# Expert loop: hand-over of the transposed-row copies between ScalarE and VectorE, and VectorE gating work sized by the item's token count

A Trainium2 kernel in raw Bass, reviewed for correctness before it was run.

## The reference

~~~python
import math
import jax, jax.numpy as jnp
from jax import lax
import numpy as np
D_MODEL = 1024
BATCH = 1
SEQ = 1024
DEPTH = 1
CHUNK = 64
Q_BLOCK = 128
HEAD_DIM = 64
SB_HEADS = 8
SW_HEADS = 8
SW_KV_HEADS = 2
SW_GROUP = SW_HEADS // SW_KV_HEADS
SB_WIDTH = SB_HEADS * HEAD_DIM
SW_WIDTH = SW_HEADS * HEAD_DIM
SW_KV_WIDTH = SW_KV_HEADS * HEAD_DIM
MIX_WIDTH = SB_WIDTH + SW_WIDTH
IN_WIDTH = 3 * SB_WIDTH + SW_WIDTH + 2 * SW_KV_WIDTH
IN_SPLITS = [SB_WIDTH, 2 * SB_WIDTH, 3 * SB_WIDTH, 3 * SB_WIDTH + SW_WIDTH,
             3 * SB_WIDTH + SW_WIDTH + SW_KV_WIDTH]
WINDOW = 128
WINDOW_CHUNKS = WINDOW // CHUNK
KV_SPAN = 2 * Q_BLOCK
N_BUCKETS = 32
MAX_DISTANCE = 128
N_EXPERTS = 32
TOP_K = 4
D_FF = 1024
SWIGLU_LIMIT = 7.0
SWIGLU_ALPHA = 1.702
MOE_BLOCK = 128
RMS_EPS = 1e-5
kernel_name = "hybrid_stickbreak_swa_sinks_moe_block"
def rms_norm(x, g):
    xf = x.astype(jnp.float32)
    y = xf * lax.rsqrt(jnp.mean(xf * xf, axis=-1, keepdims=True) + RMS_EPS)
    return (y * g.astype(jnp.float32)).astype(x.dtype)
def t5_bucket(rel):
    nb = N_BUCKETS // 2
    max_exact = nb // 2
    bucket = jnp.where(rel > 0, nb, 0)
    n = jnp.abs(rel)
    nf = jnp.maximum(n, 1).astype(jnp.float32)
    large = max_exact + (jnp.log(nf / max_exact) / math.log(MAX_DISTANCE / max_exact)
                         * (nb - max_exact)).astype(jnp.int32)
    large = jnp.minimum(large, nb - 1)
    return bucket + jnp.where(n < max_exact, n, large)
def stick_breaking_attention(q, k, v):
    S = q.shape[1]
    scale = HEAD_DIM ** -0.5
    outs = []
    for blk in range(S // Q_BLOCK):
        start = blk * Q_BLOCK
        end = start + Q_BLOCK
        kb, vb = k[:, :end], v[:, :end]
        z = jnp.einsum('bqhd,bkhd->bhqk', q[:, start:end], kb,
                       preferred_element_type=jnp.float32) * scale
        q_pos = start + jnp.arange(Q_BLOCK)
        k_pos = jnp.arange(end)
        strict = k_pos[None, :] < q_pos[:, None]
        log_1m = jnp.where(strict, jax.nn.log_sigmoid(-z), 0.0)
        between = lax.cumsum(log_1m, axis=3, reverse=True) - log_1m
        w = jnp.where(strict, jnp.exp(jax.nn.log_sigmoid(z) + between), 0.0)
        outs.append(jnp.einsum('bhqk,bkhd->bqhd', w.astype(v.dtype), vb))
    return jnp.concatenate(outs, axis=1)
def sliding_window_attention(q, k, v, rel_bias, sinks):
    B, S = q.shape[:2]
    nb = S // Q_BLOCK
    scale = HEAD_DIM ** -0.5
    qb = q.reshape(B, nb, Q_BLOCK, SW_KV_HEADS, SW_GROUP, HEAD_DIM)
    def band(t):
        tp = jnp.pad(t, ((0, 0), (Q_BLOCK, 0), (0, 0), (0, 0)))
        tp = tp.reshape(B, nb + 1, Q_BLOCK, SW_KV_HEADS, HEAD_DIM)
        return jnp.concatenate([tp[:, :-1], tp[:, 1:]], axis=2)
    kb, vb = band(k), band(v)
    s = jnp.einsum('bnqhgd,bnkhd->bnhgqk', qb, kb,
                   preferred_element_type=jnp.float32) * scale
    s = s + rel_bias.reshape(SW_KV_HEADS, SW_GROUP, Q_BLOCK, KV_SPAN)
    qi = jnp.arange(Q_BLOCK)
    kj = jnp.arange(KV_SPAN) - Q_BLOCK
    dchunk = qi[:, None] // CHUNK - kj[None, :] // CHUNK
    band_mask = (dchunk >= 0) & (dchunk <= WINDOW_CHUNKS)
    k_valid = (jnp.arange(nb)[:, None] * Q_BLOCK + kj[None, :]) >= 0
    mask = band_mask[None] & k_valid[:, None, :]
    s = jnp.where(mask[None, :, None, None], s, -jnp.inf)
    sink = jnp.broadcast_to(sinks.astype(jnp.float32).reshape(1, 1, SW_KV_HEADS, SW_GROUP, 1, 1),
                            s.shape[:-1] + (1,))
    p = jax.nn.softmax(jnp.concatenate([s, sink], axis=-1), axis=-1)[..., :-1]
    o = jnp.einsum('bnhgqk,bnkhd->bnqhgd', p.astype(v.dtype), vb)
    return o.reshape(B, S, SW_WIDTH)
def moe_ffn(h, w_router, b_router, w_gate_up, b_gate_up, w_down, b_down):
    B, S, D = h.shape
    T = B * S
    xt = h.reshape(T, D)
    logits = jnp.matmul(xt, w_router, preferred_element_type=jnp.float32) + b_router.astype(jnp.float32)
    top_val, top_idx = lax.top_k(logits, TOP_K)
    gates = jax.nn.softmax(top_val, axis=-1)
    A = T * TOP_K
    flat_e = top_idx.reshape(A)
    order = jnp.argsort(flat_e)
    sorted_e = flat_e[order]
    counts = jnp.bincount(flat_e, length=N_EXPERTS)
    padded = (counts + MOE_BLOCK - 1) // MOE_BLOCK * MOE_BLOCK
    start = jnp.cumsum(counts) - counts
    pend = jnp.cumsum(padded)
    pstart = pend - padded
    dest = pstart[sorted_e] + jnp.arange(A) - start[sorted_e]
    P = A + N_EXPERTS * MOE_BLOCK
    n_blocks = P // MOE_BLOCK
    xs = jnp.zeros((P, D), h.dtype).at[dest].set(xt[order // TOP_K])
    block_e = jnp.searchsorted(pend, jnp.arange(n_blocks) * MOE_BLOCK, side='right')
    block_e = jnp.minimum(block_e, N_EXPERTS - 1).astype(jnp.int32)
    def expert_block(args):
        xb, e = args
        gu = xb @ w_gate_up[e] + b_gate_up[e]
        gate = jnp.minimum(gu[:, :D_FF], SWIGLU_LIMIT)
        up = jnp.clip(gu[:, D_FF:], -SWIGLU_LIMIT, SWIGLU_LIMIT)
        act = (up + 1.0) * (gate * jax.nn.sigmoid(SWIGLU_ALPHA * gate))
        return act @ w_down[e] + b_down[e]
    ys = lax.map(expert_block, (xs.reshape(n_blocks, MOE_BLOCK, D), block_e)).reshape(P, D)
    y_assign = jnp.zeros((A, D), h.dtype).at[order].set(ys[dest])
    out = jnp.einsum('tkd,tk->td', y_assign.reshape(T, TOP_K, D), gates.astype(h.dtype))
    return out.reshape(B, S, D)
def setup_inputs(seed: int = 0) -> dict:
    key = jax.random.key(seed)
    ks = jax.random.split(key, 20)
    f32 = jnp.float32
    n = lambda k, shape, s: (jax.random.normal(k, shape, f32) * s)
    return {
        "x": n(ks[0], (BATCH, SEQ, D_MODEL), 1.0),
        "attn_norm": 1.0 + n(ks[1], (DEPTH, D_MODEL), 0.05),
        "w_in": n(ks[2], (DEPTH, D_MODEL, IN_WIDTH), D_MODEL ** -0.5),
        "b_in": n(ks[3], (DEPTH, IN_WIDTH), 0.02),
        "sb_out_norm": 1.0 + n(ks[4], (DEPTH, SB_WIDTH), 0.05),
        "sw_out_norm": 1.0 + n(ks[5], (DEPTH, SW_WIDTH), 0.05),
        "sinks": n(ks[6], (DEPTH, SW_HEADS), 0.5),
        "rel_bias_table": n(ks[7], (N_BUCKETS, SW_HEADS), 0.5),
        "w_out": n(ks[8], (DEPTH, MIX_WIDTH, D_MODEL), MIX_WIDTH ** -0.5),
        "b_out": n(ks[9], (DEPTH, D_MODEL), 0.02),
        "ffn_norm": 1.0 + n(ks[10], (DEPTH, D_MODEL), 0.05),
        "w_router": n(ks[11], (DEPTH, D_MODEL, N_EXPERTS), D_MODEL ** -0.5),
        "b_router": n(ks[12], (DEPTH, N_EXPERTS), 0.01),
        "w_gate_up": n(ks[13], (DEPTH, N_EXPERTS, D_MODEL, 2 * D_FF), D_MODEL ** -0.5),
        "b_gate_up": n(ks[14], (DEPTH, N_EXPERTS, 2 * D_FF), 0.02),
        "w_down": n(ks[15], (DEPTH, N_EXPERTS, D_FF, D_MODEL), D_FF ** -0.5),
        "b_down": n(ks[16], (DEPTH, N_EXPERTS, D_MODEL), 0.02),
        "final_norm": 1.0 + n(ks[17], (D_MODEL,), 0.05),
    }
def reference(x, attn_norm, w_in, b_in, sb_out_norm, sw_out_norm, sinks, rel_bias_table,
              w_out, b_out, ffn_norm, w_router, b_router, w_gate_up, b_gate_up, w_down, b_down,
              final_norm):
    B, S, _ = x.shape
    qi = jnp.arange(Q_BLOCK)
    kj = jnp.arange(KV_SPAN) - Q_BLOCK
    buckets = t5_bucket(kj[None, :] - qi[:, None])
    rel_bias = jnp.transpose(rel_bias_table.astype(jnp.float32)[buckets], (2, 0, 1))
    for l in range(DEPTH):
        h = rms_norm(x, attn_norm[l])
        proj = h @ w_in[l] + b_in[l]
        sb_q, sb_k, sb_v, sw_q, sw_k, sw_v = jnp.split(proj, IN_SPLITS, axis=-1)
        sb = stick_breaking_attention(sb_q.reshape(B, S, SB_HEADS, HEAD_DIM),
                                      sb_k.reshape(B, S, SB_HEADS, HEAD_DIM),
                                      sb_v.reshape(B, S, SB_HEADS, HEAD_DIM)).reshape(B, S, SB_WIDTH)
        sw = sliding_window_attention(sw_q.reshape(B, S, SW_HEADS, HEAD_DIM),
                                      sw_k.reshape(B, S, SW_KV_HEADS, HEAD_DIM),
                                      sw_v.reshape(B, S, SW_KV_HEADS, HEAD_DIM),
                                      rel_bias, sinks[l])
        mixed = jnp.concatenate([rms_norm(sb, sb_out_norm[l]), rms_norm(sw, sw_out_norm[l])], axis=-1)
        x = x + mixed @ w_out[l] + b_out[l]
        x = x + moe_ffn(rms_norm(x, ffn_norm[l]), w_router[l], b_router[l],
                        w_gate_up[l], b_gate_up[l], w_down[l], b_down[l])
    return rms_norm(x, final_norm)
_drawn_inputs = setup_inputs
def setup_inputs(seed=0):
    import zlib
    import numpy as np
    out = dict(_drawn_inputs(seed))
    spreads = {}
    factors = {'sinks': 6.489, 'b_gate_up': 6.841, 'b_down': 7.836}
    for name, (base, spread) in spreads.items():
        noise = np.random.default_rng([zlib.crc32(name.encode()), seed]).standard_normal(out[name].shape)
        drawn = base * np.exp(spread * noise) if base else spread * noise
        out[name] = __import__('jax').numpy.asarray(drawn.astype(out[name].dtype))
    for name, factor in factors.items():
        out[name] = (out[name] * factor).astype(out[name].dtype)
    return out
~~~

## The kernel before

This version passed the check below.

Parts that the change does not touch are left out, as marked.

~~~python
from contextlib import ExitStack
import numpy as np
import concourse.bass as bass
from concourse import mybir
ALU = mybir.AluOpType
ACT = mybir.ActivationFunctionType
AX = mybir.AxisListType
F32 = mybir.dt.float32
F32R = mybir.dt.float32r
BF16 = mybir.dt.bfloat16
I32 = mybir.dt.int32
U32 = mybir.dt.uint32
P = 128
D = 1024
S = 1024
KT = D // P
NT = S // P
HD = 64
NH = 8
FF = 1024
FT = FF // P
NE = 32
TOPK = 4
ITEM = 256
MAX_ITEMS = NE + S * TOPK // ITEM
NEG = -1.0e30
EPS = 1e-5
N_BUCKETS, MAX_DISTANCE = 32, 128
SPAN = 2 * P
REL = 384
LIMIT, ALPHA = 7.0, 1.702
LN_EXP_TABLES = 6
QK_CHUNKS, V_CHUNKS = 13, 5
CHUNKS = QK_CHUNKS + V_CHUNKS
W_SLOTS = 8
GU_SLOTS, DN_SLOTS = FT, FT // 2
C_ID, C_CAUSAL, C_TRI, C_IOTA = 0, P, 2 * P, 3 * P
C_TOK_HI = C_IOTA + ITEM
C_TOK_LO = C_TOK_HI + NT
C_PAD_ROW = C_TOK_LO + NT
C_HALF = C_PAD_ROW + 2
C_ITEM_NO = C_HALF + 1
N_OVER = MAX_ITEMS - NE
C_CODE = C_ITEM_NO + N_OVER
C_OVER = C_CODE + 3 * NE
C_MUL = C_OVER + 3 * P
C_PART = C_MUL + 3
CONST_COLS = C_PART + 3
PARTS = (4, 2, 1)
def program(nc, x, attn_norm, w_in, b_in, sb_out_norm, sw_out_norm, sinks, rel_bias_table, w_out, b_out,
# ... lines 51 to 56 left out
    h2_dram = nc.dram_tensor("h2_rows", [S, D], F32).ap()
    acc_dram = nc.dram_tensor("residual_rows", [S + ITEM, D], F32).ap()
    rel_dram = nc.dram_tensor("rel_rows", [P, NH, REL], F32).ap()
    with ExitStack() as ctx:
        base = 16512
        KB = 1024
        def at(name, shape, dtype, offset):
            return nc.alloc_sbuf_tensor_at(name, shape, dtype, offset=base + offset)
        def sem(name):
            return ctx.enter_context(nc.semaphore(name))
# ... lines 67 to 99 left out
        R, M, W, X, Y, Z, V = (18 * KB, 114 * KB, 146 * KB, 178 * KB, 186 * KB, 194 * KB, 202 * KB)
# ... lines 101 to 139 left out
        GT = at("GT", [NE, S], F32, Y + 4 * KB)
# ... lines 141 to 166 left out
        bank = ctx.enter_context(nc.psum_tensor("bank", [P, 8, 512], F32))
# ... lines 168 to 226 left out
        NU = len(units)
# ... lines 228 to 275 left out
        def _(sp):
# ... lines 277 to 364 left out
            def refill(i, e):
                for j in range(GU_SLOTS):
                    sp.wait_ge(gu_ready, FT * i + (j + 1 - FT))
                    load_gu(e, j)
                for j in range(DN_SLOTS):
                    sp.wait_ge(dn_used, FT * i + (2 * j + 2 - FT))
                    load_dn(e, j)
            with sp.Fori(1, NE) as i:
# ... lines 373 to 375 left out
            with sp.If(n_items > NE):
                with sp.Fori(NE, n_items) as i:
                    e = sp.value_load(item_tab[0:1, bass.ds(i, 1)], min_val=0, max_val=NE - 1)
                    refill(i, e)
            sp.wait_ge(dn_used, FT * n_items)
            sp.dma_start(final_bc[:], final_norm.rearrange("(a d) -> a d", a=1).to_broadcast([P, D])).then_inc(d_tail, 16)
            sp.wait_ge(d_scatter, 32 * n_items + 32)
            for t in range(NT):
                if t >= 2:
# ... lines 385 to 394 left out
        def _(pool):
            pool.wait_ge(d_const, 16)
            def rstd(ready, n, done, dst, src):
                pool.wait_ge(ready, n)
                pool.tensor_tensor(dst, src, cst[:, C_HALF:C_HALF + 1], ALU.pow).then_inc(done, 1)
            for t in range(NT):
                rstd(var_done, t + 1, rstd_done, col(16 + t), col(8 + t))
# ... lines 402 to 415 left out
            for k in range(2):
                pool.memset(y_sb[:, k], 0.0).then_inc(y_ready, 1)
            pool.wait_ge(y_ready, 2)
            for k in range(2):
                pool.dma_start(acc_dram[S + k * P:S + (k + 1) * P, :], y_sb[:, k]).then_inc(d_scatter, 16)
            pool.wait_ge(d_scatter, 32)
            pool.wait_ge(d_h2, 16 * NT)
            for k in range(2):
                pool.wait_ge(d_acc[k], 16 * (NT // 2))
            pool.wait_ge(tables_ready, 1)
            def count_only(k, done):
                pool.dma_start(tick[0:1, k], constants[0:1, 0:16]).then_inc(done, 16)
            def gather(n_tok):
                def rows(k):
                    pool.indirect_dma_start(xg[:, k], None, h2_dram,
                                            bass.IndirectOffsetOnAxis(ap=gather_idx[:, k:k + 1].bitcast(U32), axis=0)
                                            ).then_inc(d_gather, 16)
                rows(0)
                with pool.If(n_tok > P):
# ... lines 435 to 438 left out
            def add_rows(k, parts):
                pool.indirect_dma_start(acc_dram.rearrange("r (q d) -> (r q) d", q=parts), bass.IndirectOffsetOnAxis(
                    ap=scat_idx[:, k:k + 1].bitcast(U32), axis=0), y_sb[:, k, 0:D // parts], None,
                    compute_op=ALU.add).then_inc(d_scatter, 16)
            def tokens_of(n):
                return pool.value_load(item_tab[0:1, bass.ds(n + MAX_ITEMS, 1)], min_val=0, max_val=ITEM)
# ... lines 445 to 448 left out
            with pool.Fori(0, n_items) as i:
                n_tok, n_next = tokens_of(i), tokens_of(i + 1)
                pool.wait_ge(slots_ready, i + 2)
                pool.wait_ge(xgT_psum, 16 * i + 16)
                pool.sem_inc(pool_passed, 1)
                gather(n_next)
                pool.wait_ge(y_ready, 2 * i + 4)
                pool.sem_inc(pool_passed, 1)
                add_rows(0, 1)
# ... lines 458 to 469 left out
                pool.nop()
                pool.wait_ge(d_scatter, 32 * i + 64)
            for t in range(NT):
                rstd(fin_var, t + 1, fin_rstd, col(64 + t), col(56 + t))
            pool.wait_ge(d_gather, 32 * n_items + 32)
        @block.tensor
        def _(pe):
# ... lines 477 to 583 left out
            pe.wait_ge(d_wo, 32)
            pe.wait_ge(wt_done, len(groups))
            def project(t):
                if t >= 2:
# ... lines 588 to 630 left out
            def slots(n, e):
                pe.wait_ge(sel_ready, n + 1)
                for k in range(2):
                    for t in range(NT):
                        mm = pe.matmul(bank[:, 7, 8 * k:8 * k + 6], sel[:, t, P * k:P * k + P],
                                       route[:, t, bass.ds(e, 1), :].rearrange("p a b -> p (a b)"),
                                       start=(t == 0), stop=(t == NT - 1))
                mm.then_inc(slots_psum, 1)
            def turn_group(b, halves):
                for kk in range(2):
                    for a in range(halves):
                        k = 2 * b + kk
                        pe.transpose(bank[:, b, ITEM * kk + P * a:ITEM * kk + P * a + P],
                                     xg[:, a, P * k:P * k + P], ident).then_inc(xgT_psum, 2 // halves)
            def turn_rows(groups, n_tok_next):
                with pe.If(n_tok_next > P):
                    for b in groups:
# ... lines 648 to 652 left out
            def hidden(i, n):
                for j in range(FT):
                    pe.wait_ge(d_gu[j], 32 * i + 32)
                    if j >= 4:
                        pe.wait_ge(act_ready, FT * i + (j - 3))
                    for half in range(2):
                        for k in range(KT):
# ... lines 660 to 662 left out
                    if j == 2:
                        pe.wait_ge(y_ready, 2 * i + 2)
                        slots_next()
            def down(i, js, parts):
                for j in js:
                    pe.wait_ge(act_ready, FT * i + j + 1)
                    if j % 2 == 0:
                        pe.wait_ge(d_dn[j // 2], 16 * i + 16)
                    pe.wait_ge(split_ready, FT * i + j + 1)
                    w = dn_w[:, j // 2, j % 2, :]
                    w_h, w_l = w_high[:, j % 4], w_low[j % 4 // 2][:, j % 2]
# ... lines 674 to 689 left out
            def item(i, n, parts, n_next):
                hidden(i, n)
                pe.wait_ge(d_gather, 32 * i + 64)
                pe.wait_ge(act_ready, FT * i + FT - 1)
                turn_rows(range(3), n_next)
                pe.wait_ge(slots_ready, i + 2)
                down(i, range(2), parts)
                pe.wait_ge(act_ready, FT * i + FT)
                turn_rows([3], n_next)
                down(i, range(2, FT), parts)
            def tokens_of(n):
                return pe.value_load(item_tab[0:1, bass.ds(n + MAX_ITEMS, 1)], min_val=0, max_val=ITEM)
            pe.wait_ge(tables_ready, 1)
            slots(0, 0)
            pe.wait_ge(d_gather, 32)
            turn_rows(range(4), tokens_of(0))
            pe.wait_ge(tables_ready, 2)
            n_items = pe.value_load(item_tab[0:1, 3 * MAX_ITEMS:3 * MAX_ITEMS + 1], min_val=NE, max_val=MAX_ITEMS - 1)
            with pe.Fori(0, n_items) as i:
                e_next = pe.value_load(item_tab[0:1, bass.ds(i + 1, 1)], min_val=0, max_val=NE - 1)
                n_tok, n_next = tokens_of(i), tokens_of(i + 1)
                pe.wait_ge(xgT_ready, 4 * i + 4)
                def slots_next():
                    slots(i + 1, e_next)
                with pe.If(n_tok > 192):
                    item(i, 256, 1, n_next)
                with pe.Else():
                    with pe.If(n_tok > 160):
                        item(i, 192, 2, n_next)
                    with pe.Else():
                        with pe.If(n_tok > 128):
                            item(i, 160, 4, n_next)
                        with pe.Else():
                            item(i, 128, 0, n_next)
                        pe.nop()
                    pe.nop()
                pe.nop()
            pe.wait_ge(d_tail, 16)
            for t in range(NT):
                if t == 0:
                    pe.wait_ge(y_ready, 2 * n_items + 2)
                if t >= 2:
                    pe.wait_ge(fin_sum, t - 1)
# ... lines 733 to 737 left out
        def _(act):
# ... lines 739 to 746 left out
            def square(t):
                act.wait_ge(d_x[t % 3], 16 * (t // 3 + 1))
                chain(act.activation(junk[:], xt[:, t % 3], ACT.Square, accum_out=col(t)))
                act.sem_inc(ssq_done, 1)
            square(0)
            square(1)
            for t in range(NT):
                if t + 2 < NT:
                    square(t + 2)
                act.wait_ge(xnT_ready, 2 * t + 1)
                act.copy(hT[:, 0:4, P * t:P * t + P], bank[:, 4, :].rearrange("p (k t) -> p k t", k=4)
                         ).then_inc(hT_done, 1)
            def softplus_tail(u):
# ... lines 760 to 767 left out
            def weights(u):
# ... lines 769 to 773 left out
                else:
                    a = tC[:, h % 4, 0:blocks(u) * P]
                    hh = head(u)
                    chain(act.activation(a, a, ACT.Exp, bias=neg_max[:, i % 2, hh:hh + 1],
                                         accum_out=row_sum[:, i % 2, hh:hh + 1]))
                    act.sem_inc(w_ready, 1)
            def mix_square(i, part):
                n = 2 * i + part
                act.wait_ge(o_row_done, n + 1)
                chain(act.activation(junk[:, 0:512], o_row[:, part], ACT.Square, accum_out=col(24 + n)))
                act.sem_inc(mix_ssq, 1)
            def sink_term(i):
                act.wait_ge(es_in, i + 1)
                act.activation(sw_den[:, 1], sw_den[:, 0], ACT.Exp).then_inc(es_done, 1)
            for u in range(NU + 1):
                if u < NU and units[u][2] == "sb":
                    softplus_tail(u)
                if u >= 1:
                    weights(u - 1)
                    i, h, kind = units[u - 1]
                    if kind == "sw" and h == 3:
                        mix_square(i, 0)
                    if kind == "sw" and h == 7:
                        sink_term(i)
                    if kind == "sb" and h == 3 and i >= 1:
                        mix_square(i - 1, 1)
            mix_square(NT - 1, 1)
            def x2_square(t):
                act.wait_ge(x2_ready, t + 1)
                chain(act.activation(bank[:, 2 * (t % 2):2 * (t % 2) + 2, :], x2[:, t % 2].rearrange("p (h d) -> p h d", h=2),
                                     ACT.Square, accum_out=col(t)))
                act.sem_inc(x2_ssq, 1)
            def h2_turned(t):
                for g in range(2):
                    act.wait_ge(h2T_psum, 2 * t + g + 1)
                    act.copy(h2T[:, 4 * g:4 * g + 4, :], bank[:, 4 + g, :].rearrange("p (k t) -> p k t", k=4)
                             ).then_inc(h2T_ready, 1)
            def soft_gates(t):
                act.wait_ge(ex_in, t + 1)
                act.activation(exl[:], lg[:], ACT.Exp, bias=col(80)).then_inc(ex_done, 1)
            x2_square(0)
            for t in range(NT):
                if t + 1 < NT:
                    x2_square(t + 1)
                h2_turned(t)
                soft_gates(t)
            for b in range(4):
                act.wait_ge(xgT_psum, 4 * b + 4)
                act.copy(xgT[:, 2 * b:2 * b + 2, :], bank[:, b, :].rearrange("p (k t) -> p k t", k=2)
                         ).then_inc(xgT_ready, 1)
            act.wait_ge(tables_ready, 2)
            n_items = act.value_load(item_tab[0:1, 3 * MAX_ITEMS:3 * MAX_ITEMS + 1], min_val=NE, max_val=MAX_ITEMS - 1)
            def gated_rows(i):
                act.wait_ge(dn_used, FT * i + FT)
                act.wait_ge(cur_ready, i + 1)
                act.wait_ge(d_scatter, 32 * i + 32)
                for a in range(2):
                    act.activation(y_sb[:, a].rearrange("p (h d) -> p h d", h=2), bank[:, 4 + 2 * a:6 + 2 * a, :],
                                   ACT.Copy, scale=gate_cur[:, a:a + 1]).then_inc(y_ready, 1)
            def high_part(i, j):
                act.wait_ge(d_dn[j // 2], 16 * i + 16)
                if j >= 4:
                    act.wait_ge(dn_used, FT * i + (j - 3))
                act.copy(w_high[:, j % 4], dn_w[:, j // 2, j % 2]).then_inc(high_ready, 1)
            with act.Fori(0, n_items) as i:
                for j in range(FT):
                    act.wait_ge(gate_ready, FT * i + j + 1)
                    act.activation(s_t[:, j % 2], g_t[:, j % 2], ACT.Sigmoid, scale=ALPHA).then_inc(sig_ready, 1)
                    if 3 <= j < 7:
                        high_part(i, j - 3)
                for j in range(4, FT):
                    high_part(i, j)
                gated_rows(i)
            for t in range(NT):
                act.wait_ge(fin_sum, t + 1)
                act.activation(xg[:, 0], fin[:, t % 2], ACT.Square, accum_out=col(t)).then_inc(act_step, 1)
                steps[0] += 1
                act.wait_ge(act_step, steps[0])
                act.sem_inc(fin_ssq, 1)
        @block.vector
        def _(dve):
            steps = [0]
            def chain(ins):
                steps[0] += 1
                ins.then_inc(dve_step, 1)
                dve.wait_ge(dve_step, steps[0])
            dve.wait_ge(d_const, 16)
            dve.memset(ones_b[:], 1.0)
            dve.memset(wrt[:, KT:KT + 2], 0.0)
            dve.tensor_copy(tri_b[:], cst[:, C_TRI:C_TRI + P])
            dve.tensor_copy(ident_b[:], ident)
            dve.tensor_copy(causal_b[:], cst[:, C_CAUSAL:C_CAUSAL + P])
            def variance(ssq, n, width, dst, src, done):
                dve.wait_ge(ssq, n)
                dve.tensor_scalar(dst, src, 1.0 / width, EPS, ALU.mult, ALU.add).then_inc(done, 1)
            dve.wait_ge(d_attn, 16)
            variance(ssq_done, 1, D, col(8), col(0), var_done)
            def turned_half(t):
                dve.wait_ge(xnT_ready, 2 * t + 2)
                dve.tensor_copy(hT[:, 4:8, P * t:P * t + P], bank[:, 5, :].rearrange("p (k t) -> p k t", k=4)
                                ).then_inc(hT_done2, 1)
            for t in range(NT):
                if t + 1 < NT:
                    variance(ssq_done, t + 2, D, col(8 + t + 1), col(t + 1), var_done)
                dve.wait_ge(rstd_done, t + 1)
                if t >= 2:
                    dve.wait_ge(xnT_ready, 2 * (t - 1))
                dve.scalar_tensor_tensor(xn[:, t % 2], xt[:, t % 3], col(16 + t), attn_bc[:], ALU.mult, ALU.mult
                                         ).then_inc(xn_done, 1)
                if t >= 1:
                    turned_half(t - 1)
            turned_half(NT - 1)
            dve.wait_ge(setup_pe, 1)
            dve.tensor_copy(rel_row[:], bank[0:NH, 7, 0:REL]).then_inc(setup_done, 1)
            dve.wait_ge(setup_pe, 2)
            dve.tensor_copy(gu_bias[:], bank[:, 6, :])
            chain(dve.tensor_copy(qk_bias[:], bank[:, 3, 0:QK_CHUNKS]))
            gub = gu_bias[:].rearrange("p (e t) -> p e t", t=16)
            dve.tensor_scalar(up_bias1[:].rearrange("p (e t) -> p e t", t=8), gub[:, :, 8:16], 1.0, None, ALU.add
                              ).then_inc(setup_done, 1)
            dve.wait_ge(d_vb, 80)
            for c in range(CHUNKS):
                for half in range(2):
# ... lines 897 to 899 left out
                    if c < QK_CHUNKS:
                        query = c < 4 or 8 <= c < 12
                        dve.tensor_scalar(qkT[:, c, 512 * half:512 * half + 512], src, qk_bias[:, c:c + 1],
                                          HD ** -0.5 if query else 1.0, ALU.add, ALU.mult).then_inc(proj_done, 1)
                    else:
                        f0 = P * (c - QK_CHUNKS)
# ... lines 906 to 920 left out
            def window(u):
# ... lines 922 to 932 left out
                chain(dve.tensor_tensor_reduce(tc, z(u), swbias[:, hh, SPAN - n:SPAN], 1.0, sinks_bc[:, hh:hh + 1],
                                               ALU.add, ALU.max, m))
                dve.tensor_scalar(m, m, -1.0, None, ALU.mult).then_inc(logw_ready, 1)
            def empty(key):
                n = blocks(key) if isinstance(key, int) else 4
# ... lines 938 to 974 left out
            def mix_rows(i, part):
# ... lines 976 to 979 left out
                dve.scalar_tensor_tensor(o_row[:, part], o_row[:, part], col(40 + n), mix_bc[:, part],
                                         ALU.mult, ALU.mult).then_inc(mix_ready, 1)
            for u in range(NU + 1):
                if u < NU:
# ... lines 984 to 1022 left out
            def routing(t):
# ... lines 1024 to 1027 left out
                chain(dve.max(top8[:], lg[:]))
                dve.tensor_scalar(col(80), top8[:, 0:1], -1.0, None, ALU.mult).then_inc(ex_in, 1)
                v4 = top8[:, TOPK - 1:TOPK]
                chain(dve.tensor_scalar(gtm[:], lg[:], v4, None, ALU.is_gt))
# ... lines 1032 to 1042 left out
                chain(dve.reciprocal(col(84), col(83)))
                chain(dve.tensor_scalar(g, g, col(84), None, ALU.mult))
                dve.sem_inc(gates_ready, 1)
                part = [route[:, t, :, 3 + k] for k in range(3)]
                chain(dve.tensor_copy(part[0], g))
# ... lines 1048 to 1050 left out
                chain(dve.tensor_copy(part[2], rk[:]))
                dve.tensor_scalar(route[:, t, :, 0], maskf[:], 0.0, cst[:, C_TOK_HI + t:C_TOK_HI + t + 1], ALU.mult, ALU.add)
                dve.tensor_scalar(route[:, t, :, 1], maskf[:], 0.0, cst[:, C_TOK_LO + t:C_TOK_LO + t + 1], ALU.mult, ALU.add)
                chain(dve.memset(route[:, t, :, 2], 1.0))
            def places(t):
                dve.wait_ge(rank_ready, t + 1)
                chain(dve.scalar_tensor_tensor(pos[:, t, :], bank[:, 7, 0:NE], 1.0, mask_b[:, t, :], ALU.add, ALU.mult))
                chain(dve.tensor_scalar(pos[:, t, :], pos[:, t, :], -1.0, None, ALU.add))
                dve.tensor_copy(GT[:, P * t:P * t + P], bank[0:NE, 7, P:2 * P]).then_inc(pos_ready, 1)
# ... lines 1060 to 1072 left out
            dve.memset(item_base[:], 0.0)
            dve.memset(item_tab[:], 0)
            first_n, first_c = over2[:, 0, 0:NE], over2[:, 0, NE:2 * NE]
            chain(dve.tensor_scalar(first_n, cnt[:], float(ITEM), None, ALU.min))
            dve.tensor_copy(item_tab[:, MAX_ITEMS:MAX_ITEMS + NE], first_n)
            dve.tensor_copy(item_tab[:, 0:NE], cst[:, C_CODE:C_CODE + NE])
            chain(dve.tensor_scalar(first_c, first_n, float(P + P // 2), None, ALU.is_gt))
            chain(dve.scalar_tensor_tensor(first_c, first_n, float(P + P // 4), first_c, ALU.is_gt, ALU.add))
            chain(dve.tensor_copy(item_tab[:, 2 * MAX_ITEMS:2 * MAX_ITEMS + NE], first_c))
            dve.sem_inc(tables_ready, 1)
            def further_items():
                for c in range(3):
                    chain(dve.tensor_scalar(flags[:, c, :], cnt[:], float(ITEM * (c + 1)), None, ALU.is_gt))
                fl = flags[:].rearrange("p c e -> p (c e)")
                chain(dve.tensor_tensor_scan(prefix[:], fl, fl, 0.0, ALU.add, ALU.max))
                chain(dve.tensor_scalar(item_tab[:, 3 * MAX_ITEMS:3 * MAX_ITEMS + 1], prefix[:, 3 * NE - 1:3 * NE],
                                        float(NE), None, ALU.add))
                dve.sem_inc(tables_ready, 1)
                wide = [P, N_OVER, 3 * NE]
                chain(dve.tensor_tensor(over[:], prefix[:].unsqueeze(1).to_broadcast(wide),
                                        cst[:, C_ITEM_NO:C_ITEM_NO + N_OVER].unsqueeze(2).to_broadcast(wide), ALU.is_equal))
                chain(dve.tensor_tensor(over[:], over[:], fl.unsqueeze(1).to_broadcast(wide), ALU.mult))
                chain(dve.tensor_tensor(over2[:], over[:], cst[:, C_CODE:C_CODE + 3 * NE].unsqueeze(1).to_broadcast(wide), ALU.mult))
                chain(dve.tensor_reduce(st[:, 0:N_OVER], over2[:], AX.X, ALU.add))
                for c in range(3):
                    chain(dve.tensor_tensor(over2[:, :, c * NE:(c + 1) * NE], over[:, :, c * NE:(c + 1) * NE],
                                            cnt[:].unsqueeze(1).to_broadcast([P, N_OVER, NE]), ALU.mult))
                chain(dve.tensor_reduce(st[:, 32:32 + N_OVER], over2[:], AX.X, ALU.add))
                chain(dve.tensor_reduce(st[:, 48:48 + N_OVER], over[:], AX.X, ALU.add))
# ... lines 1102 to 1104 left out
                chain(dve.tensor_tensor(hi, hi, prefix[:, 0:N_OVER], ALU.add))
                chain(dve.scalar_tensor_tensor(lo, hi, float(-NE), lo, ALU.mult, ALU.add))
                chain(dve.tensor_copy(item_tab[:, NE:MAX_ITEMS], lo))
                chain(dve.tensor_tensor(hi, hi, st[:, 48:48 + N_OVER], ALU.add))
                chain(dve.tensor_scalar(item_base[:, NE:MAX_ITEMS], hi, float(ITEM), None, ALU.mult))
                chain(dve.tensor_tensor(lo, st[:, 32:32 + N_OVER], item_base[:, NE:MAX_ITEMS], ALU.subtract))
                chain(dve.tensor_scalar(lo, lo, float(ITEM), None, ALU.min))
                chain(dve.tensor_copy(item_tab[:, MAX_ITEMS + NE:2 * MAX_ITEMS], lo))
                chain(dve.tensor_scalar(hi, lo, float(P + P // 2), None, ALU.is_gt))
                chain(dve.scalar_tensor_tensor(hi, lo, float(P + P // 4), hi, ALU.is_gt, ALU.add))
                chain(dve.tensor_copy(item_tab[:, 2 * MAX_ITEMS + NE:3 * MAX_ITEMS], hi))
                dve.sem_inc(tables_ready, 1)
            iota = cst[:, C_IOTA:C_IOTA + P]
            def select(n, e, cls):
                for t in range(NT):
                    place = pos[:, t, bass.ds(e, 1)]
                    dve.tensor_scalar(sel[:, t, 0:P], iota, item_base[:, bass.ds(n, 1)], place, ALU.add, ALU.is_equal)
                    ins = dve.tensor_scalar(sel[:, t, P:2 * P], cst[:, bass.ds(cls * P + C_OVER, P)],
                                            item_base[:, bass.ds(n, 1)], place, ALU.add, ALU.is_equal)
                ins.then_inc(sel_ready, 1)
            def read_slots(n, own, cls):
                dve.wait_ge(slots_psum, n + 1)
                src = bank[:, 7, 0:16].rearrange("p (k c) -> p k c", k=2)
                own(dve.tensor_copy(slot_f[:, :, 0], src[:, :, 0]))
                own(dve.tensor_tensor(slot_f[:, :, 0], slot_f[:, :, 0], src[:, :, 1], ALU.add))
                own(dve.tensor_copy(gather_idx[:], slot_f[:, :, 0]))
                own(dve.tensor_scalar(slot_f[:, :, 1], src[:, :, 2], -1.0, 1.0, ALU.mult, ALU.add))
                own(dve.tensor_tensor(slot_f[:, :, 1], slot_f[:, :, 1], cst[:, C_PAD_ROW:C_PAD_ROW + 2], ALU.mult))
                own(dve.tensor_tensor(slot_f[:, :, 1], slot_f[:, :, 1], slot_f[:, :, 0], ALU.add))
                own(dve.tensor_scalar(slot_f[:, 1:2, 1], slot_f[:, 1:2, 1], cst[:, bass.ds(cls + C_MUL, 1)],
                                      cst[:, bass.ds(cls + C_PART, 1)], ALU.mult, ALU.add))
                own(dve.tensor_copy(scat_next[:], slot_f[:, :, 1]))
                own(dve.tensor_copy(slot_f[:, :, 2], src[:, :, 3]))
                own(dve.tensor_tensor(slot_f[:, :, 2], slot_f[:, :, 2], src[:, :, 4], ALU.add))
                own(dve.tensor_tensor(gate_next[:], slot_f[:, :, 2], src[:, :, 5], ALU.add))
                dve.sem_inc(slots_ready, 1)
            def take_rows(n, groups):
                for b in groups:
                    dve.wait_ge(xgT_psum, 16 * n + (4 * b + 4))
                    dve.tensor_copy(xgT[:, 2 * b:2 * b + 2, :], bank[:, b, :].rearrange("p (k t) -> p k t", k=2)
                                    ).then_inc(xgT_ready, 1)
            cls_0 = dve.value_load(item_tab[0:1, 2 * MAX_ITEMS:2 * MAX_ITEMS + 1], min_val=0, max_val=2)
            select(0, 0, cls_0)
            read_slots(0, chain, cls_0)
            further_items()
            dve.wait_ge(d_h2, 16 * NT)
            for k in range(2):
                dve.wait_ge(d_acc[k], 16 * (NT // 2))
            n_items = dve.value_load(item_tab[0:1, 3 * MAX_ITEMS:3 * MAX_ITEMS + 1], min_val=NE, max_val=MAX_ITEMS - 1)
            OWN = 3 * FT + 2 + 11
            start = steps[0]
            with dve.Fori(0, n_items) as i:
                e = dve.value_load(item_tab[0:1, bass.ds(i, 1)], min_val=0, max_val=NE - 1)
                e_next = dve.value_load(item_tab[0:1, bass.ds(i + 1, 1)], min_val=0, max_val=NE - 1)
                cls_next = dve.value_load(item_tab[0:1, bass.ds(i + (2 * MAX_ITEMS + 1), 1)], min_val=0, max_val=2)
                done = [0]
                def own(ins):
                    done[0] += 1
                    ins.then_inc(dve_step, 1)
                    dve.wait_ge(dve_step, OWN * i + (start + done[0]))
                def clamp(j):
                    dve.wait_ge(gu_ready, FT * i + j + 1)
                    b = bank[:, j % 4, :]
                    dve.tensor_scalar(g_t[:, j % 2], b[:, 0:ITEM], gu_bias[:, bass.ds(e * 16 + j, 1)], LIMIT,
                                      ALU.add, ALU.min).then_inc(gate_ready, 1)
                    own(dve.tensor_scalar(u_t[:, j % 2], b[:, ITEM:2 * ITEM], up_bias1[:, bass.ds(e * 8 + j, 1)],
                                          LIMIT + 1, ALU.add, ALU.min))
                    own(dve.scalar_tensor_tensor(p_t[:, j % 2], u_t[:, j % 2], 1.0 - LIMIT, g_t[:, j % 2],
                                                 ALU.max, ALU.mult))
                def hidden_out(j):
                    dve.wait_ge(sig_ready, FT * i + j + 1)
                    dve.tensor_tensor(actT[:, j, :], p_t[:, j % 2], s_t[:, j % 2], ALU.mult)
                    own(dve.tensor_tensor(act_high[:, j], p_t[:, j % 2, 0:P], s_t[:, j % 2, 0:P], ALU.mult))
                    dve.tensor_tensor(act_low[:, j], actT[:, j, 0:P], act_high[:, j], ALU.subtract).then_inc(act_ready, 1)
                def low_part(j):
                    dve.wait_ge(high_ready, FT * i + j + 1)
                    dve.tensor_tensor(w_low[j % 4 // 2][:, j % 2], dn_w[:, j // 2, j % 2], w_high[:, j % 4],
                                      ALU.subtract).then_inc(split_ready, 1)
                for j in range(FT):
                    clamp(j)
                    if j >= 4:
                        low_part(j - 4)
                    hidden_out(j)
                    if j == 2:
                        dve.wait_ge(y_ready, 2 * i + 2)
                        dve.wait_ge(d_scatter, 32 * i + 32)
                        own(dve.tensor_copy(gate_cur[:], gate_next[:]))
                        own(dve.tensor_copy(scat_idx[:], scat_next[:]))
                        dve.sem_inc(cur_ready, 1)
                    if j == 0:
                        dve.wait_ge(slots_psum, i + 1)
                        select(i + 1, e_next, cls_next)
                    if j == 3:
                        dve.wait_ge(d_gather, 32 * i + 32)
                        read_slots(i + 1, own, cls_next)
                take_rows(i + 1, range(4))
                for j in range(4, FT):
                    low_part(j)
                assert done[0] == OWN, done[0]
            dve.wait_ge(d_tail, 32)
            for t in range(NT):
                dve.wait_ge(fb_ready, t + 1)
                dve.wait_ge(d_fin[t % 2], 16 * (t // 2 + 1))
                rows = fin[:, t % 2].rearrange("p (h d) -> p h d", h=2)
                dve.tensor_tensor(rows, bank[:, 4 + 2 * (t % 2):6 + 2 * (t % 2), :], rows, ALU.add).then_inc(fin_sum, 1)
                variance(fin_ssq, t + 1, D, col(56 + t), col(t), fin_var)
                dve.wait_ge(fin_rstd, t + 1)
                dve.scalar_tensor_tensor(fin[:, t % 2], fin[:, t % 2], col(64 + t), final_bc[:], ALU.mult, ALU.mult
                                         ).then_inc(fin_ready, 1)
def shape_constants():
    c = np.zeros((P, CONST_COLS), np.float32)
    row = np.arange(P)
    c[:, C_ID:C_ID + P] = np.eye(P)
    c[:, C_CAUSAL:C_CAUSAL + P] = np.where(row[None, :] < row[:, None], 0.0, NEG)
    c[:, C_TRI:C_TRI + P] = row[:, None] < row[None, :]
    c[:, C_IOTA:C_IOTA + ITEM] = np.arange(ITEM)
    token = row[:, None] + P * np.arange(NT)[None, :]
    c[:, C_TOK_HI:C_TOK_HI + NT] = token // 32 * 32
    c[:, C_TOK_LO:C_TOK_LO + NT] = token % 32
    c[:, C_PAD_ROW:C_PAD_ROW + 2] = S + row[:, None] + P * np.arange(2)[None, :]
    c[:, C_HALF] = -0.5
    c[:, C_ITEM_NO:C_ITEM_NO + N_OVER] = 1 + np.arange(N_OVER)
    c[:, C_CODE:C_CODE + 3 * NE] = np.arange(3 * NE)
    for k, parts in enumerate(PARTS):
        c[:, C_OVER + k * P:C_OVER + (k + 1) * P] = P + row % (P // parts)
        c[:, C_MUL + k] = parts
        c[:, C_PART + k] = row // (P // parts)
    return c
def relative_buckets():
    half, exact = N_BUCKETS // 2, N_BUCKETS // 4
    rel = np.arange(REL) - (2 * P - 1)
    n = np.abs(rel)
    ratio = np.log(np.maximum(n, 1).astype(np.float32) / np.float32(exact)) / np.float32(np.log(MAX_DISTANCE / exact))
    large = np.minimum(exact + (ratio * np.float32(half - exact)).astype(np.int32), half - 1)
    bucket = np.where(rel > 0, half, 0) + np.where(n < exact, n, large)
    return (bucket[None, :] == np.arange(N_BUCKETS)[:, None]).astype(np.float32)
_INS = ["x", "attn_norm", "w_in", "b_in", "sb_out_norm", "sw_out_norm", "sinks", "rel_bias_table", "w_out", "b_out",
        "ffn_norm", "w_router", "b_router", "w_gate_up", "b_gate_up", "w_down", "b_down", "final_norm"]
def kernel(**inputs):
    import concourse.bacc as bacc
    from concourse.bass_utils import run_bass_kernel_spmd
# ... lines 1246 to 1249 left out
    args = [nc.dram_tensor(n, a.shape, mybir.dt.from_np(a.dtype), kind="ExternalInput").ap() for n, a in arrays.items()]
    args.append(nc.dram_tensor("out_0", (1, S, D), F32, kind="ExternalOutput").ap())
# ... lines 1252 to 1255 left out
~~~

## The change

The change takes load off VectorE in the expert loop. ScalarE now copies the first two transposed PSUM banks of the next item into `xgT`, and VectorE keeps the last two. VectorE also branches on the item's token count, so items of at most 160 tokens run the clamp and gating on 160 columns instead of 256. `low_part(3)` moves behind the last hidden tile so that `act_ready` for tile 7 comes sooner.

~~~diff
--- before.py
+++ after.py
@@ -816,12 +816,14 @@
                 if t + 1 < NT:
                     x2_square(t + 1)
                 h2_turned(t)
                 soft_gates(t)
-            for b in range(4):
-                act.wait_ge(xgT_psum, 4 * b + 4)
-                act.copy(xgT[:, 2 * b:2 * b + 2, :], bank[:, b, :].rearrange("p (k t) -> p k t", k=2)
-                         ).then_inc(xgT_ready, 1)
+            def turned_rows(n, groups):
+                for b in groups:
+                    act.wait_ge(xgT_psum, 16 * n + (4 * b + 4))
+                    act.copy(xgT[:, 2 * b:2 * b + 2, :], bank[:, b, :].rearrange("p (k t) -> p k t", k=2)
+                             ).then_inc(xgT_ready, 1)
+            turned_rows(0, range(4))
             act.wait_ge(tables_ready, 2)
             n_items = act.value_load(item_tab[0:1, 3 * MAX_ITEMS:3 * MAX_ITEMS + 1], min_val=NE, max_val=MAX_ITEMS - 1)
             def gated_rows(i):
                 act.wait_ge(dn_used, FT * i + FT)
@@ -840,8 +842,9 @@
                     act.wait_ge(gate_ready, FT * i + j + 1)
                     act.activation(s_t[:, j % 2], g_t[:, j % 2], ACT.Sigmoid, scale=ALPHA).then_inc(sig_ready, 1)
                     if 3 <= j < 7:
                         high_part(i, j - 3)
+                turned_rows(i + 1, range(2))
                 for j in range(4, FT):
                     high_part(i, j)
                 gated_rows(i)
             for t in range(NT):
@@ -1161,44 +1164,53 @@
                 def own(ins):
                     done[0] += 1
                     ins.then_inc(dve_step, 1)
                     dve.wait_ge(dve_step, OWN * i + (start + done[0]))
-                def clamp(j):
+                n_tok = dve.value_load(item_tab[0:1, bass.ds(i + MAX_ITEMS, 1)], min_val=0, max_val=ITEM)
+                def clamp(j, n):
                     dve.wait_ge(gu_ready, FT * i + j + 1)
                     b = bank[:, j % 4, :]
-                    dve.tensor_scalar(g_t[:, j % 2], b[:, 0:ITEM], gu_bias[:, bass.ds(e * 16 + j, 1)], LIMIT,
+                    dve.tensor_scalar(g_t[:, j % 2, 0:n], b[:, 0:n], gu_bias[:, bass.ds(e * 16 + j, 1)], LIMIT,
                                       ALU.add, ALU.min).then_inc(gate_ready, 1)
-                    own(dve.tensor_scalar(u_t[:, j % 2], b[:, ITEM:2 * ITEM], up_bias1[:, bass.ds(e * 8 + j, 1)],
+                    own(dve.tensor_scalar(u_t[:, j % 2, 0:n], b[:, ITEM:ITEM + n], up_bias1[:, bass.ds(e * 8 + j, 1)],
                                           LIMIT + 1, ALU.add, ALU.min))
-                    own(dve.scalar_tensor_tensor(p_t[:, j % 2], u_t[:, j % 2], 1.0 - LIMIT, g_t[:, j % 2],
+                    own(dve.scalar_tensor_tensor(p_t[:, j % 2, 0:n], u_t[:, j % 2, 0:n], 1.0 - LIMIT, g_t[:, j % 2, 0:n],
                                                  ALU.max, ALU.mult))
-                def hidden_out(j):
+                def hidden_out(j, n):
                     dve.wait_ge(sig_ready, FT * i + j + 1)
-                    dve.tensor_tensor(actT[:, j, :], p_t[:, j % 2], s_t[:, j % 2], ALU.mult)
+                    dve.tensor_tensor(actT[:, j, 0:n], p_t[:, j % 2, 0:n], s_t[:, j % 2, 0:n], ALU.mult)
                     own(dve.tensor_tensor(act_high[:, j], p_t[:, j % 2, 0:P], s_t[:, j % 2, 0:P], ALU.mult))
                     dve.tensor_tensor(act_low[:, j], actT[:, j, 0:P], act_high[:, j], ALU.subtract).then_inc(act_ready, 1)
                 def low_part(j):
                     dve.wait_ge(high_ready, FT * i + j + 1)
                     dve.tensor_tensor(w_low[j % 4 // 2][:, j % 2], dn_w[:, j // 2, j % 2], w_high[:, j % 4],
                                       ALU.subtract).then_inc(split_ready, 1)
-                for j in range(FT):
-                    clamp(j)
-                    if j >= 4:
-                        low_part(j - 4)
-                    hidden_out(j)
-                    if j == 2:
-                        dve.wait_ge(y_ready, 2 * i + 2)
-                        dve.wait_ge(d_scatter, 32 * i + 32)
-                        own(dve.tensor_copy(gate_cur[:], gate_next[:]))
-                        own(dve.tensor_copy(scat_idx[:], scat_next[:]))
-                        dve.sem_inc(cur_ready, 1)
-                    if j == 0:
-                        dve.wait_ge(slots_psum, i + 1)
-                        select(i + 1, e_next, cls_next)
-                    if j == 3:
-                        dve.wait_ge(d_gather, 32 * i + 32)
-                        read_slots(i + 1, own, cls_next)
-                take_rows(i + 1, range(4))
+                def hidden_tiles(n):
+                    done[0] = 0
+                    for j in range(FT):
+                        clamp(j, n)
+                        if 4 <= j < 7:
+                            low_part(j - 4)
+                        hidden_out(j, n)
+                        if j == 2:
+                            dve.wait_ge(y_ready, 2 * i + 2)
+                            dve.wait_ge(d_scatter, 32 * i + 32)
+                            own(dve.tensor_copy(gate_cur[:], gate_next[:]))
+                            own(dve.tensor_copy(scat_idx[:], scat_next[:]))
+                            dve.sem_inc(cur_ready, 1)
+                        if j == 0:
+                            dve.wait_ge(slots_psum, i + 1)
+                            select(i + 1, e_next, cls_next)
+                        if j == 3:
+                            dve.wait_ge(d_gather, 32 * i + 32)
+                            read_slots(i + 1, own, cls_next)
+                with dve.If(n_tok > P + P // 4):
+                    hidden_tiles(ITEM)
+                with dve.Else():
+                    hidden_tiles(P + P // 4)
+                dve.nop()
+                low_part(3)
+                take_rows(i + 1, range(2, 4))
                 for j in range(4, FT):
                     low_part(j)
                 assert done[0] == OWN, done[0]
             dve.wait_ge(d_tail, 32)
~~~

## The check

The check is the build for the chip, then a run in the instruction-level simulator with its race detector on. The run must end, and the outputs must be finite and agree with the reference within bounds. The ways it can end:

A. it passes
B. a data race: two accesses to the same memory (SBUF, PSUM or DRAM) that nothing orders, a PSUM bank conflict among them
C. a semaphore race: a wait that different increments can meet, or an increment or clear that is not ordered with a wait and can change what the wait sees
D. deadlock or hang: instructions wait on each other for ever, whether the build finds the cycle, the simulator stops, or the run times out
E. NaN or inf turns up in an output or on the way
F. wrong values: finite, but they differ from the reference by more than the check allows
G. a read of memory that was never written or still holds another tile's data, or an access out of bounds
H. the build refuses the kernel: no space, an operand or instruction that the hardware rules do not allow, or a check of the builder such as low-precision accumulation
I. the chip stops the program with an error

## The review, before the run

**Stale columns of `g_t` (least trusted place).** `clamp` now writes `g_t[:, j % 2, 0:n]` with n = 160 or 256. ScalarE still runs `act.activation(s_t[:, j % 2], g_t[:, j % 2], ACT.Sigmoid, scale=ALPHA)` over all 256 columns. The average is 1024·4/32 = 128 tokens per expert, so item 0 probably takes the 160 branch. Columns 160:256 then hold whatever that SBUF last held.
- The results in `s_t[:, :, 160:256]` are never used, because `hidden_out` reads `s_t[:, j % 2, 0:n]`. A later 256-wide item rewrites `g_t` and `s_t` first.
- The exposure is NaN if those bytes were never written. The allocation lines are not shown. The phase regions R to V fill SBUF and are reused by offset (`GT` at `Y + 4 * KB`), so earlier phases very likely wrote them with finite data.
- Ordering holds: ScalarE waits on `gate_ready`, and the old code already wrote these bytes from VectorE at this point.

**Width against PE.** PE uses 256, 192, 160 or 128 columns with thresholds 192, 160 and 128. VectorE uses 256 above 160, otherwise 160. Each VectorE width covers PE's width. For 129 to 160 tokens, `down` with parts = 4 should need columns 128:160, which are written. For 128 or fewer, the extra 32 columns are stale PSUM, as before, and feed nothing.

**`xgT_ready`.** There are four increments per item, now two from ScalarE and two from VectorE, unordered with each other. The only wait shown is `pe.wait_ge(xgT_ready, 4 * i + 4)`. It needs all four, and neither engine can run an item ahead, because the next `xgT_psum` increments come after that wait. No partial count is waited for.

**`xgT_psum`.** Each group adds 4, with either one or two halves, so an item adds 16 in bank order 0 to 3. ScalarE waits for 16(i+1)+4 and +8; VectorE for +12 and +16. PE turns rows for the next item even on the last trip, so those waits are met.

**Banks 0 to 3.** PE turns banks 0–2 after `act_ready` 8i+7, when clamps 4, 5 and 6 have been read. Bank 3 waits for 8i+8. ScalarE reads banks 0 and 1 only after their transposes. PE rewrites them only after `xgT_ready`. No two engines share a bank unordered.

**`xgT` reuse.** The transposes follow every `hidden` matmul of item i in PE order, so the copies cannot overtake reads of the old rows. ScalarE and VectorE write disjoint slices.

**Deadlock.** ScalarE finishes all sigmoids and high parts 0–3 before `turned_rows(i + 1, range(2))`. PE reaches those transposes with `act_ready` 8i+7 and the gather, which need nothing later from ScalarE. PE's `down` 0 and 1 need `split_ready` 8i+2, supplied at j = 4 and 5. VectorE's `low_part(3)` needs `high_ready` 8i+4, issued after sigmoid 6. Bank 3 needs only `down` 0, 1 and `act_ready` 8i+8. `high_part(4)` then needs `dn_used` 8i+1. No cycle closes.

**`dve_step`.** Each branch resets `done[0] = 0` and makes 3·8 + 2 + 11 = 37 owned steps, which equals `OWN`. Whichever branch runs, the absolute waits agree and the assertion holds.

**`w_low` and `w_high`.** The order of low parts is still 0 to 7. Slot reuse is held by `dn_used` through `high_part`. For `low_part(3)`, ScalarE's preceding `gated_rows(i - 1)` has waited for all eight `down` steps.

**Control flow and build.** The If/Else followed by `dve.nop()` follows the form PE uses. The count comes from the same `item_tab` column PE reads. ScalarE's copy is the instruction already used for item 0, so dtype and operand rules are met.

**Tail.** ScalarE's extra copies precede `gated_rows`. VectorE's copies precede the low parts that PE's final `down` steps need. SP's waits on `dn_used` and `d_scatter` therefore still cover them.

Chances: A 77%, B 4%, C 4%, D 3%, E 4%, F 2%, G 4%, H 2%, I 0%.

Forecast: A.

## The result

The version read memory that it had not written, or went out of bounds.

~~~text
RuntimeError: Attempt to read data for sbuf tensor g_t_93 (id: 50) accessed memory that's potentially conflicting with
  - wo_sb_91 (line 64, 
~~~

## The repair

A later version passed the same check. Against the failing version:

~~~diff
--- before.py
+++ after.py
@@ -832,23 +832,31 @@
                 for a in range(2):
                     act.activation(y_sb[:, a].rearrange("p (h d) -> p h d", h=2), bank[:, 4 + 2 * a:6 + 2 * a, :],
                                    ACT.Copy, scale=gate_cur[:, a:a + 1]).then_inc(y_ready, 1)
             def high_part(i, j):
                 act.wait_ge(d_dn[j // 2], 16 * i + 16)
                 if j >= 4:
                     act.wait_ge(dn_used, FT * i + (j - 3))
                 act.copy(w_high[:, j % 4], dn_w[:, j // 2, j % 2]).then_inc(high_ready, 1)
             with act.Fori(0, n_items) as i:
-                for j in range(FT):
-                    act.wait_ge(gate_ready, FT * i + j + 1)
-                    act.activation(s_t[:, j % 2], g_t[:, j % 2], ACT.Sigmoid, scale=ALPHA).then_inc(sig_ready, 1)
-                    if 3 <= j < 7:
-                        high_part(i, j - 3)
+                n_tok = act.value_load(item_tab[0:1, bass.ds(i + MAX_ITEMS, 1)], min_val=0, max_val=ITEM)
+                def sigmoids(n):
+                    for j in range(FT):
+                        act.wait_ge(gate_ready, FT * i + j + 1)
+                        act.activation(s_t[:, j % 2, 0:n], g_t[:, j % 2, 0:n], ACT.Sigmoid, scale=ALPHA
+                                       ).then_inc(sig_ready, 1)
+                        if 3 <= j < 7:
+                            high_part(i, j - 3)
+                with act.If(n_tok > P + P // 4):
+                    sigmoids(ITEM)
+                with act.Else():
+                    sigmoids(P + P // 4)
+                act.nop()
                 turned_rows(i + 1, range(2))
                 for j in range(4, FT):
                     high_part(i, j)
                 gated_rows(i)
             for t in range(NT):
                 act.wait_ge(fin_sum, t + 1)
                 act.activation(xg[:, 0], fin[:, t % 2], ACT.Square, accum_out=col(t)).then_inc(act_step, 1)
                 steps[0] += 1
                 act.wait_ge(act_step, steps[0])
~~~

## Why

**The fault.** `clamp(j, n)` can now write only part of a `g_t` slot: `dve.tensor_scalar(g_t[:, j % 2, 0:n], b[:, 0:n], ...)`, with n = 160 (`P + P // 4`) or 256 (`ITEM`). The one ScalarE reader of `g_t` kept its old width: `act.activation(s_t[:, j % 2], g_t[:, j % 2], ACT.Sigmoid, scale=ALPHA)`. In the narrow branch VectorE writes columns 0:160 and ScalarE reads 0:256. Ninety-six columns are read that the `clamp` of that tile has not written.

**Order of events.** `gate_ready` orders the read after the write, so this is not a race. The semaphore says that the `g_t` write in `clamp` has finished, and nothing says that it covered the operand.

Before the change, the same wait guaranteed all 256 columns. That full write was also what first made the bytes of `g_t` its own. The kernel places tensors by hand with `nc.alloc_sbuf_tensor_at`, and phases reuse the same offsets. The message says that the read of `g_t` meets bytes potentially conflicting with `wo_sb`, and "line 64" is the `return` inside the helper `at`. So the unwritten tail of `g_t` still counted as `wo_sb`, and the simulator refused the read.

**Which trip.** In a wide item, j = 0 and j = 1 fill both slots completely, and later reads find only `g_t` data. If the check acts when the instruction runs, the refused read therefore belongs to trip 0, in the narrow branch, at j = 0 or j = 1. That in turn means that item 0 had at most 160 tokens. This is inferred. The message is cut off and names neither instruction nor trip.

**The repair.** These lines remove the fault:
- `n_tok = act.value_load(item_tab[0:1, bass.ds(i + MAX_ITEMS, 1)], min_val=0, max_val=ITEM)` loads the same table entry that VectorE loads.
- `with act.If(n_tok > P + P // 4):` makes the same comparison as VectorE's branch, so both engines choose the same n for every item.
- `act.activation(s_t[:, j % 2, 0:n], g_t[:, j % 2, 0:n], ACT.Sigmoid, scale=ALPHA` reads exactly what `clamp` wrote in that trip.

This is a cure and not a silencing: the stale columns are no longer read. `s_t[:, :, 160:256]` is no longer written in the narrow branch, and `hidden_out` does not need it there, since it reads `s_t[:, j % 2, 0:n]`.

The move of the `gate_ready` wait and the `high_part` calls into `sigmoids` only carries the old loop body into both branches. `act.nop()` closes the If/Else as the other engines do. The repair leaves alone `turned_rows`, the `take_rows(i + 1, range(2, 4))` split, `hidden_tiles` and the later `low_part(3)`. The repaired version passed with all of them; of these, `hidden_tiles` takes part in the fault, by handing the narrow n to `clamp`, and the others did not cause this failure.

**Not settled.** The allocation offsets, and so how many of the 96 columns lie over `wo_sb`, cannot be read from what is printed. The message may name further tensors after the cut.

## On a chip

By the code shown, the chip would probably give correct results: ScalarE would take sigmoids of leftover bytes into `s_t` columns 160:256, which `hidden_out` does not read in the narrow branch and which a wide item rewrites before use. The cost would be wasted ScalarE time, since the Trainium skill page "ScalarE: Activation LUTs" has activation time growing per element. This rests on the code and was not run on a chip.

## The review in hindsight

The review put its finger on the right place, "Stale columns of `g_t` (least trusted place)", and then closed it on the wrong question. It wrote "The exposure is NaN if those bytes were never written" and settled that with "earlier phases very likely wrote them with finite data". Finite leftovers answer only the NaN question. Bytes written by an earlier tensor at the same offset still belong to that tensor, and the simulator refuses such a read whatever the value. The review's own remark that the regions are "reused by offset" was the argument for G, yet G got 4% and A 77%.

The next step, "the old code already wrote these bytes from VectorE at this point", was said of ordering, which does hold, but it should have sounded the alarm: for columns 160:256 in the narrow branch, that write is what the change removed. The observation that the results "are never used" was sound, but it does not bear on whether the simulator allows the read.

The section "Width against PE" compared VectorE's widths with those of PE only. The mismatch between `g_t[:, j % 2, 0:n]` and ScalarE's unchanged `g_t[:, j % 2]` had already been named in the first section, so what was missed is its consequence and not the mismatch. The offsets that name `wo_sb` are left out above, and missing that name is no fault of the review.

## What to carry to other kernels

When a change narrows a write, list every reader of that buffer on every engine and compare operand widths, because a semaphore proves only that the writer finished and not that it covered the operand. With hand-placed SBUF tensors that share offsets between phases, the tail of a buffer that has not yet been fully written can still belong to an earlier tensor, and the simulator rejects the read even when its result is discarded. If the width depends on a run-time value, let producer and consumer branch on the same table entry so that the width written covers the width read, for example with the same threshold, unless earlier writes of the same tensor have already filled the rest.
